# A change to a kernel

A Trainium2 kernel in raw Bass. Each change is traced through the code before it is run; then its result is given, and at the end why.

## The inputs

From the reference program:

~~~python
D_MODEL = 1024
BATCH = 1
SEQ = 256
DEPTH = 2
EPS = 1e-6
ROPE_THETA = 10000.0
MIX_WIDTH = 1024
RET_HEADS = 4
RET_HEAD_DIM = 128
RET_WIDTH = RET_HEADS * RET_HEAD_DIM
RET_CHUNK = 128
HGRN_HEADS = 4
HGRN_DK = 128
HGRN_DV = 128
HGRN_WIDTH = HGRN_HEADS * HGRN_DK
HGRN_CHUNK = 64
AB_IN = 4 * RET_WIDTH + 4 * HGRN_WIDTH
SB_HEADS = 4
SB_HEAD_DIM = 128
SB_WIDTH = SB_HEADS * SB_HEAD_DIM
DIFF_HEADS = 4
DIFF_QK_DIM = 64
DIFF_V_DIM = 128
DIFF_WIDTH = DIFF_HEADS * DIFF_V_DIM
CD_IN = 3 * SB_WIDTH + 3 * DIFF_WIDTH
Q_BLOCK = 128
N_GROUPS = 4
EXPERTS_PER_GROUP = 8
N_EXPERTS = N_GROUPS * EXPERTS_PER_GROUP
TOP_K = 2
EXPERT_FF = 512
ROW_BLOCK = 256
kernel_name = "hybrid_ret_hgrn2_stickbreak_diffattn_hiermoe"
F32 = jnp.float32
~~~

The reference program's inputs, by name, type and shape:

~~~text
x: float32 [1, 256, 1024]
positions: int32 [1, 256]
norm_mix: float32 [2, 1024]
norm_ffn: float32 [2, 1024]
w_in_ab: float32 [1, 1024, 4096]
w_out_ab: float32 [1, 1024, 1024]
ret_gnorm: float32 [1, 4, 128]
hgrn_lb_logits: float32 [3, 512]
hgrn_onorm: float32 [1, 4, 128]
w_in_cd: float32 [1, 1024, 3072]
w_out_cd: float32 [1, 1024, 1024]
diff_qnorm: float32 [1, 64]
diff_knorm: float32 [1, 64]
diff_lam_q1: float32 [1, 64]
diff_lam_k1: float32 [1, 64]
diff_lam_q2: float32 [1, 64]
diff_lam_k2: float32 [1, 64]
diff_subln: float32 [1, 128]
router_group_w: float32 [2, 1024, 4]
router_group_b: float32 [2, 4]
router_expert_w: float32 [2, 1024, 32]
router_expert_b: float32 [2, 32]
w_gate: float32 [2, 32, 1024, 512]
w_up: float32 [2, 32, 1024, 512]
w_down: float32 [2, 32, 512, 1024]
~~~

## The kernel

This version passes the check below. Parts that the changes do not touch are left out, as marked.

~~~python
from contextlib import ExitStack
import math
import numpy as np
import concourse.bass as bass
from concourse import mybir
ALU = mybir.AluOpType
ACT = mybir.ActivationFunctionType
F32 = mybir.dt.float32
I32 = mybir.dt.int32
AX = mybir.AxisListType.X
P = 128
SEQ = 256
D = 1024
LOG_EXP = "natural_log_exp_and_others"
TC = SEQ // P
KC = D // P
HEADS = 4
HD = 128
# ... lines 19 to 23 left out
N_GROUPS = 4
PER_GROUP = 8
N_EXPERTS = N_GROUPS * PER_GROUP
FF = 512
FC = FF // P
TILE = 4
SLOTS = P // TILE
QUADS = N_EXPERTS // TILE
OVER_ROUNDS = SEQ // SLOTS - 1
FIRST_CONSTS = 2 * KC + P + 96
KEPT_CONSTS = FIRST_CONSTS + 2 * P + 32 + N_EXPERTS + 2 * 36
N_SMALL = 2
TABLES = ((("lbt", (3, HEADS)), ("gcol", (KC,)), ("rw", (KC, 36))),
          (("dg", (2, 64)), ("dlam", (4, 64)), ("subln", (HD,)), ("gcol", (KC,)), ("rw", (KC, 36))))
RING = 6
WIDE = 6
UNIT = 4096
HALF = UNIT // 2
UNITS_IN = (8, 6)
UNITS_OUT = 2
PLACES_IN = ((0, 1, 2, 3, 4, 5, 0, 1), (4, 5, 0, 1, 2, 3))
# ... lines 45 to 53 left out
BIG = 1e30
LAM_INIT = 0.8 - 0.6 * math.exp(-0.3 * 1)
TWO_PI_HI = 6.28125
TWO_PI_LO = 2 * math.pi - 6.28125
ROUND = 1.5 * 2.0 ** 23
# ... lines 59 to 64 stand in the diff
OUT_BANK = (4, 0)
X_BANK = (0, 4)
MIX_BANKS = ((0, 2), (6, 4))
# ... lines 68 to 70 left out
def shape_constants():
# ... lines 72 to 93 left out
    where, at = {}, 0
# ... lines 95 to 97 left out
    return np.ascontiguousarray(np.concatenate([a.astype(np.float32) for a in parts.values()], 1)), where
class InTurn:
    def __init__(self, eng, sem, base=0):
        self.eng, self.sem, self.base, self.n = eng, sem, base, 0
    def __call__(self, instruction):
        self.n += 1
        instruction.then_inc(self.sem, 1)
        self.eng.wait_ge(self.sem, self.base + self.n)
def build(nc, t, where, const_width, stop_after=4):
    with ExitStack() as ctx:
        def sb(name, shape, dt=F32):
            return ctx.enter_context(nc.sbuf_tensor(name, shape, dt))
# ... lines 110 to 115 left out
        mixed = sb("mixed", [P, TC, D])
        small = sb("small", [P, 96])
        pos_i = sb("pos_i", [P, TC], I32)
        rope_kept = sb("rope_kept", [P, 2, TC, 32])
        psum = ctx.enter_context(nc.psum_tensor("psum", [P, 8, 512], F32))
# ... lines 121 to 130 left out
        hT = part("last", KC * SEQ, "p (c t) -> p c t", c=KC)
# ... lines 132 to 138 left out
        def const(name):
            a, b = where[name]
            if b <= KEPT_CONSTS:
                return consts[:, a:b]
            tables, start = (masks0, KEPT_CONSTS) if b <= LAYER1_CONSTS else (masks1, LAYER1_CONSTS)
            return tables[:, a - start:b - start]
        gain_cols = const("gain_cols").rearrange("p (l c) -> p l c", l=2)
        rb = const("router_b").rearrange("p (l n) -> p l n", l=2)
        ident, before = const("ident"), const("before")
# ... lines 148 to 180 left out
        sel = sb("sel", [P, TC, P])[:, :, :]
        selw = sb("selw", [P, TC, P])[:, :, :]
        spread = sb("spread", [P, TC, P])[:, :, :]
        sig = sb("sig", [P, FF])[:, :]
# ... lines 185 to 190 stand in the diff
        wtab = sb("wtab", [P, TC, N_EXPERTS + TILE])[:, :, :]
        picked = sb("picked", [P, TC, N_EXPERTS])[:, :, :]
        xT = mixed[:, 0, :].rearrange("p (c s) -> p c s", c=KC)
        act_h = mixed[:, 1, 0:FF].rearrange("p (c s) -> p c s", c=FC)
        actT = mixed[:, 1, FF:2 * FF].rearrange("p (c s) -> p c s", c=FC)
        lbw = sb("lbw", [P, 4, HEADS])
        tables = [part(f"final{l}", sum(math.prod(shape) for _, shape in TABLES[l])) for l in range(2)]
        def table(l, wanted, names="abc"):
            at = 0
            for name, shape in TABLES[l]:
                if name == wanted:
                    v = tables[l][:, at:at + math.prod(shape)]
# ... lines 203 to 207 left out
        lbt, dg, dlam, subln = table(0, "lbt"), table(1, "dg"), table(1, "dlam"), table(1, "subln")
        gcol, rw = [[table(l, name) for l in range(2)] for name in ("gcol", "rw")]
        over_i = sb("over_i", [P, 2], I32)
        names = ["small_landed", "tables_landed", "sums_started", "begin_landed", "gather_begun", "xT_begun", "half_landed", "x_first_landed", "x_second_landed", "first_landed", "pos_landed", "lb_landed", "masks0_landed", "masks_landed", "consts_landed", "filler_ready", "gain_landed", "gain_used", "unit_used", "stored",
                 "act_turn", "dve_turn", "rope_args", "rope_ready", "pos_ready",
                 "squares", "normed", "x_start_turned", "hT_first", "hT_second", "hT_third", "diag_ready", "row_done", "f_scaled", "q_scaled", "lb_in", "lb_exp",
# ... lines 214 to 223 stand in the diff
        unit_landed = [sem(f"unit_landed{i}") for i in range(RING + WIDE)]
        over_landed = {(l, i): sem(f"over{l}_landed{i}") for l in range(2) for i in range(OVER_BUFFERS)}
        MOE_NAMES = ["sel_ready", "gathered", "xT_ready", "sig_ready", "act_ready",
# ... lines 227 to 237 left out
        def moe_base(layer):
            return unit_base(layer) + UNITS_IN[layer] + UNITS_OUT
# ... lines 240 to 264 left out
        def and_wait(eng, instruction, signal, value):
            instruction.then_inc(signal, 1)
            eng.wait_ge(signal, value)
# ... lines 268 to 271 left out
        def flat(a):
            return a.rearrange("p a b -> p (a b)")
# ... lines 274 to 276 left out
        def _(sp):
# ... lines 278 to 313 left out
            for b, signal in enumerate((S["begin_landed"], unit_landed[unit_place(0, 0)])):
                sp.dma_start(slot(0, 0)[:, b * HALF:(b + 1) * HALF], t["w_in"][0, :, b * HALF:(b + 1) * HALF]).then_inc(signal, 16)
# ... lines 316 to 322 left out
            for which, name in enumerate(("ret_gnorm", "hgrn_onorm")):
                sp.dma_start(retg[:, which, :], t[name].rearrange("a h d -> a (h d)").broadcast_to([P, GROUP_W])).then_inc(
                    S["small_landed"], 16)
            for layer in range(2):
                base = unit_base(layer)
                if layer == 1:
                    for n in range(4):
                        load_in(layer, n)
                    sp.wait_ge(S["unit_used"], last_use(0, RING + WIDE - 1))
                    sp.dma_start(tables[1], t["tables1"]).then_inc(S["tables_landed"], 16)
                    sp.wait_ge(S["gain_used"], 1)
                    sp.wait_ge(S["unit_used"], last_use(0, RING + WIDE - 2))
                sp.dma_start(gain[:, :], t["norm_ffn"][layer:layer + 1, :].broadcast_to([P, D])).then_inc(S["gain_landed"], 16)
                for n in range(4, UNITS_IN[layer]):
                    load_in(layer, n)
                if layer == 1:
                    sp.wait_ge(S["finished"], 2 * TC)
# ... lines 340 to 342 left out
                mb = moe_base(layer)
                for u in range(TILE):
                    load_expert_unit(layer, u)
                sp.wait_ge(S["gated"], 2 + layer)
                if layer == 1:
# ... lines 348 to 358 stand in the diff
                        load_expert_unit(layer, u)
                    elif u % 2 == 0:
                        load_pair(layer, u)
                sp.wait_ge(S["route_ready"], layer + 1)
                count = sp.value_load(over_i[0:1, layer:layer + 1], min_val=0, max_val=SEQ)
                with sp.If(count > SLOTS):
                    sp.wait_ge(S["unit_used"], mb + n_moe)
# ... lines 366 to 384 left out
            for b in range(2):
                for tc in range(TC):
                    cols = slice(b * 512, (b + 1) * 512)
                    sp.wait_ge(S["finished"], 4 + 2 * b + tc + 1)
                    sp.dma_start(out[:, tc, cols], x[:, tc, cols]).then_inc(S["stored"], 16)
            sp.wait_ge(S["stored"], 16 * 2 * TC)
        ACC, GATE, UP, YB = 0, 4, 5, 6
        def wait_matrices(eng, layer, rnd, i, matrices):
            if isinstance(rnd, int):
                eng.wait_ge(S["unit_used"], i * PER_QUAD + (moe_base(layer) + matrices * TILE))
# ... lines 395 to 409 left out
        def moe_pe(pe, layer, over, rnd):
# ... lines 411 to 441 left out
            def matrix(i, matrix, out, inp, rows, width, halfway=lambda: None, quarterway=lambda: None):
# ... lines 443 to 448 left out
                for c in range(rows - per if last else rows):
# ... lines 450 to 457 left out
                    for n in range(width // 512):
                        for e in range(TILE):
# ... lines 460 to 462 left out
                            unit, at = (units[c // per], (e * per + c % per) * width) if quartered else (units[e], c * width)
# ... lines 464 to 483 left out
            def quad(i, last=False):
                first = not over and i == 0
# ... lines 486 to 518 left out
            def last_half(n):
# ... lines 520 to 523 left out
                for e in range(TILE):
                    slots = slice(e * SLOTS, (e + 1) * SLOTS)
                    at = n * HALF + e * 512
# ... lines 527 to 585 left out
        def moe_dve(dve, layer, over, rnd, after_one_hots=None):
# ... lines 587 to 631 left out
        def add_experts(dve, layer):
            for n in range(2):
                for tc in range(TC):
                    part_ = x[:, tc, 512 * n:512 * (n + 1)]
                    dve.wait_ge(M[layer]["spread_done"], 2 * n + tc + 1)
                    nc.vector.tensor_copy(part_, psum[:, ACC + 2 * tc + n, :]).then_inc(S["finished"], 1)
# ... lines 638 to 648 left out
        def take_root(act, turn):
            col, count = ROOTS[len(roots_taken)]
            roots_taken.append(col)
            act.wait_ge(S["root_in"], len(roots_taken))
            y = small[:, 64:64 + count]
            turn(nc.scalar.activation(y, small[:, col:col + count], ACT.Ln))
# ... lines 655 to 669 stand in the diff
                if layer == 0:
                    pe.wait_ge(S[("x_first_landed", "x_second_landed")[tc]], 16)
                else:
                    pe.wait_ge(S["finished"], 2 * half + tc + 1)
                for c in range(4 * half, 4 * half + 4):
# ... lines 675 to 693 left out
        def begin_dve(dve, turn, layer):
# ... lines 695 to 697 left out
            gained(dve, layer, 0, 0, KC).then_inc(S["hT_first"], 1)
            dve.wait_ge(S["x_start_turned"], TC * layer + 2)
            gained(dve, layer, 1, KC // 2, KC).then_inc(S["hT_third"], 1)
# ... lines 701 to 705 left out
            dve.wait_ge(S["row_done"], layer + 1)
            turn(nc.vector.tensor_copy(inv_row, psum[:, 5, 0:SEQ]))
        def by_row(dst, banks):
# ... lines 709 to 717 stand in the diff
        def keep_xT(layer, tc, halves, copy):
# ... lines 719 to 724 stand in the diff
                    from_c = 4 * OUT_ORDER[layer][half] + c
                    mm = pe.transpose(psum[:, MIX_BANKS[layer][half] + c // 2, (c % 2) * SEQ + tc * P:(c % 2) * SEQ + (tc + 1) * P],
                                      mixed[:, tc, from_c * P:(from_c + 1) * P], ident)
            mm.then_inc(S["mix_turned"], 1)
        def mixT(half):
            return hT[:, 4:8, :] if half else y_sb.rearrange("p (c t) -> p c t", c=4)
# ... lines 731 to 734 left out
        def _(pe):
            def project(layer, n, meanwhile=None):
# ... lines 737 to 753 left out
                mm.then_inc(S["unit_used"], 1)
            def project_first(meanwhile):
                w = slot(0, 0).rearrange("p (c n) -> p c n", c=KC)
                def some(m, chunks):
# ... lines 758 to 770 left out
                mm.then_inc(S["unit_used"], 1)
            def wait_hT(layer, first):
# ... lines 773 to 777 left out
            def inverse_row(layer):
# ... lines 779 to 781 left out
                pe.matmul(psum[:, 5, 0:SEQ], ones[:, 0:P], flat(diag), start=True, stop=True).then_inc(S["row_done"], 1)
# ... lines 783 to 785 left out
            def attend(bank, hd, s, v):
                cols = slice(hd * HD, (hd + 1) * HD)
# ... lines 788 to 797 left out
            def turn_half(layer, half):
                pe.wait_ge(S["gated"], 2 * layer + half + 1)
                if layer == 0:
                    pe.wait_ge(proj_used[half], 4)
                else:
                    pe.wait_ge(S["diff_aT"], HEADS)
                turn_mixed(pe, layer, half)
            def project_out(layer, meanwhile):
                for half in range(2):
# ... lines 807 to 838 stand in the diff
                pe.wait_ge(S["picked_ready"], layer + 1)
                both = picked.rearrange("p c e -> p (c e)")
                pe.matmul(psum[:, 5, 0:64], before, both, start=True, stop=False, skip_group_check=True)
                mm = pe.matmul(psum[:, 5, 32:64], ones[:, 0:P], picked[:, 0, :], start=False, stop=True, skip_group_check=True)
                mm.then_inc(S["ranks_done"], 1)
                pe.matmul(psum[:, 4, 0:32], ones[:, 0:P], picked[:, 0, :], start=True, stop=False)
                mm = pe.matmul(psum[:, 4, 0:32], ones[:, 0:P], picked[:, 1, :], start=False, stop=True)
                mm.then_inc(S["ranks_done"], 1)
# ... lines 847 to 862 left out
            def scores_hgrn(hd):
                pe.wait_ge(S["near_ready"], 1)
                bank = next_scores()
                def at(t):
# ... lines 867 to 871 left out
                for width, x_level in reversed(list(zip(LEVELS, levels))):
                    for lo in range(0, SEQ, 2 * width):
                        mid = lo + width
                        cols = at(mid) if width < P else P
# ... lines 876 to 957 left out
            def stick_attend():
                pe.wait_ge(S["val_ready"], 4)
                pe.wait_ge(S["stick_a"], HEADS)
                for hd in range(HEADS):
                    cols = slice(hd * HD, (hd + 1) * HD)
                    at = (hd % 2) * SEQ
# ... lines 964 to 993 left out
        def _(act):
# ... lines 995 to 1001 left out
            def keep_turned(dst, n):
                act.wait_ge(S["turned"], n)
                nc.scalar.copy(dst.rearrange("p (b a) t -> p b (a t)", b=2), psum[:, 6:8, :]).then_inc(S["turned_sb"], 1)
            def keep_first_half(layer):
                act.wait_ge(S["mix_turned"], 2 * layer + 1)
                keep_mixT(layer, 0, nc.scalar.copy).then_inc(S["mixT_ready"], 1)
# ... lines 1008 to 1019 stand in the diff
                act.wait_ge(S["top_diff"], layer + 1)
                nc.scalar.activation(rt[:, 8:10], rt[:, 8:10], ACT.Exp).then_inc(S["top_exp"], 1)
                nc.scalar.preload_act_table(ACT.Sigmoid)
# ... lines 1023 to 1027 left out
            def keep_values(dst, g, ready):
                wait_projected(act, g + 1)
                scaled(flat(dst), g, ACT.Copy).then_inc(S["val_ready"], 1)
                act.wait_ge(S["val_ready"], ready)
                nc.scalar.copy(small[0:1, 61:62], small[0:1, 60:61]).then_inc(proj_used[g % 2], 1)
# ... lines 1033 to 1039 left out
            nc.scalar.activation(lbt[:, :, :], lbt[:, :, :], ACT.Exp).then_inc(S["lb_exp"], 1)
# ... lines 1041 to 1049 left out
            nc.scalar.activation(flat(near_q), tmp, ACT.Exp).then_inc(S["mid_exp"], 1)
            for i, x_level in enumerate(levels):
                act.wait_ge(S["level_in"], i + 1)
                nc.scalar.activation(flat(x_level), flat(x_level), ACT.Exp).then_inc(S["level_exp"], 1)
            act.wait_ge(S["q_scaled"], 1)
            nc.scalar.activation(flat(q2T), flat(qT), ACT.Sigmoid).then_inc(S["q_sig"], 1)
# ... lines 1056 to 1061 left out
            nc.scalar.activation(tmp, flat(psum[:, 6:8, :]), ACT.Square).then_inc(S["sq_out"], 1)
# ... lines 1063 to 1095 left out
            def diff_exp(hd):
                act.wait_ge(S["diff_max"], hd + 1)
                s = dss[:, hd % 2]
                at = 16 * (hd % 2)
                for tc, cols in enumerate((slice(0, P), slice(P, TRI))):
                    for c in range(2):
                        j = at + 2 * tc + c
                        ins = nc.scalar.activation(s[:, c, cols], s[:, c, cols], ACT.Exp, scale=-1.0, bias=small[:, 8 + j:9 + j],
                                                   accum_out=small[:, 12 + j:13 + j])
                ins.then_inc(S["diff_exp"], 1)
            def diff_keep(hd):
                act.wait_ge(S["diff_turned"], hd + 1)
                nc.scalar.copy(diff_aT[:, hd, :], psum[:, TURN_BANKS[hd], 0:TRI]).then_inc(S["diff_aT"], 1)
# ... lines 1109 to 1113 left out
            nc.scalar.activation(small[:, 40:42], small[:, 40:42], ACT.Exp).then_inc(S["lam_exp"], 1)
# ... lines 1115 to 1132 left out
            nc.scalar.activation(tmp1, flat(psum[:, 0:2, :]), ACT.Square).then_inc(S["sq_out"], 1)
# ... lines 1134 to 1143 left out
        @block.gpsimd
        def _(pool):
            nc.gpsimd.memset(flat(spread), 0.0).then_inc(S["filler_ready"], 1)
# ... lines 1147 to 1158 stand in the diff
            V = nc.vector
# ... lines 1160 to 1178 stand in the diff
                n = GROUP_W // width
                x1, x2 = src[:, :, :, 0:half], src[:, :, :, half:width]
                for_all = lambda tab: tab.unsqueeze(2).broadcast_to([P, TC, n, half])
                c, s = for_all(cols[:, 1]), for_all(cols[:, 0])
                turn(V.tensor_tensor(t1, x1, c, ALU.mult))
                turn(V.tensor_tensor(t2, x2, s, ALU.mult))
                turn(V.tensor_tensor(dst[:, :, :, 0:half], t1, t2, ALU.subtract))
                turn(V.tensor_tensor(t1, x2, c, ALU.mult))
                turn(V.tensor_tensor(t2, x1, s, ALU.mult))
                return V.tensor_tensor(dst[:, :, :, half:width], t1, t2, ALU.add)
            def gain_router(l):
                V.tensor_tensor(rw[l], rw[l], gcol[l].unsqueeze(2).broadcast_to([P, KC, 36]), ALU.mult).then_inc(S["router_ready"], 1)
            def inverse_rms(squares, col, count, width):
                r = small[:, col:col + count]
                turn(V.tensor_reduce(r, squares, AX, ALU.add))
                inverse_root(dve, V.tensor_scalar(r, r, 1.0 / width, EPS, ALU.mult, ALU.add), turn, col, count)
                return r
            def route(layer):
                def r3(at, n):
# ... lines 1198 to 1247 stand in the diff
                                            ALU.add, ALU.mult))
            def largest_count(layer):
                sc = rt[:, 18:19]
                dve.wait_ge(S["ranks_done"], 2 * layer + 2)
                turn(V.tensor_reduce(sc[:, 0:1], psum[:, 4, 0:32], AX, ALU.max))
                and_wait(dve, V.tensor_copy(over_i[:, layer:layer + 1], sc[:, 0:1]), S["route_ready"], layer + 1)
            def gates(layer):
                def r3(at, n):
                    return rt[:, at:at + TC * n].rearrange("p (c n) -> p c n", c=TC)
# ... lines 1257 to 1262 stand in the diff
                dve.wait_ge(S["top_exp"], layer + 1)
                turn(V.tensor_scalar(w1, rt[:, 8:10], 1.0, None, ALU.add))
                turn(V.reciprocal(w1, w1))
                turn(V.tensor_tensor(w1, w1, pg, ALU.mult))
                turn(V.tensor_tensor(w2, w1, rt[:, 8:10], ALU.mult))
# ... lines 1268 to 1273 left out
            def take_over_rounds(layer):
                with dve.If(dve.value_load(over_i[0:1, layer:layer + 1], min_val=0, max_val=SEQ) > SLOTS):
                    with dve.Fori(0, OVER_ROUNDS) as r:
                        m = M[layer]
                        V.tensor_scalar(rank[:, :, :], rank[:, :, :], -float(SLOTS), None, ALU.add).then_inc(m["round_done"], 1)
# ... lines 1279 to 1291 left out
            and_wait(dve, V.tensor_scalar(sin_t, sin_t, 3.14159, -3.14159, ALU.min, ALU.max), S["rope_args"], 1)
# ... lines 1293 to 1296 left out
            and_wait(dve, V.tensor_tensor(lbt[:, :, :], lbt[:, :, :], lb4.unsqueeze(1).broadcast_to([P, 3, HEADS]), ALU.subtract),
# ... lines 1298 to 1316 left out
            for hd in range(HEADS):
                cols = slice(hd * SEQ, (hd + 1) * SEQ)
# ... lines 1319 to 1353 left out
            def rope_ret(g, col):
                wait_projected(dve, g + 1)
                t12 = tmp.rearrange("p (a c h d) -> p a c h d", a=2, c=TC, h=HEADS)
                and_wait(dve, rope_by_head(heads(proj(g)), heads(mixed[:, :, col:col + GROUP_W]), HD, rope[:, :, :, 0:64],
                                           t12[:, 0], t12[:, 1]), S["roped"], g - 1)
                V.memset(small[:, 4:5], 0.0).then_inc(proj_used[g % 2], 1)
# ... lines 1360 to 1362 left out
            def silu_gate(g, dst):
# ... lines 1364 to 1367 left out
                and_wait(dve, r, proj_used[g % 2], 4)
            def gated_norm(which, bank, col):
# ... lines 1370 to 1373 left out
                and_wait(dve, V.tensor_tensor(heads(out), o, r.rearrange("p (c h) -> p c h", c=TC).unsqueeze(3)
# ... lines 1375 to 1387 left out
            mask(2, st2[:, 2, :], const("causal_scale"))
            for hd in range(HEADS):
                if hd >= 2:
                    dve.wait_ge(S["pv_done"], hd - 1)
                mask(3 + hd, st[:, hd % 2, :], decay(hd))
            mask(7, st2[:, 3, :], const("causal_scale"))
            dve.wait_ge(S["small_landed"], 16 * N_SMALL)
            gain_router(0)
            gated_norm(0, 6, 0)
            silu_gate(6, flat(kT))
            gate_it(0, kT, 0)
            gated_norm(1, 4, GROUP_W)
            silu_gate(7, flat(qT))
# ... lines 1401 to 1411 left out
            def stick_in(hd):
# ... lines 1413 to 1418 left out
                and_wait(dve, V.scalar_tensor_tensor(sbe, z, -1.0, z, ALU.mult, ALU.max), S["stick_abs"], hd + 1)
            def stick_l(hd):
                dve.wait_ge(S["stick_log"], hd + 1)
                and_wait(dve, V.scalar_tensor_tensor(sbl, sbz[:, hd % 2, :], 0.0, sbe, ALU.max, ALU.add), S["stick_l"], hd + 1)
            def stick_out(hd):
                dve.wait_ge(S["stick_r"], hd + 1)
                and_wait(dve, V.tensor_tensor(sta[:, hd, :], sbz[:, hd % 2, :], psum[:, 5, 0:TRI], ALU.subtract),
                         S["stick_arg"], hd + 1)
            def qk_norm_rope(n):
# ... lines 1428 to 1430 left out
                r3 = r.rearrange("p (c n) -> p c n", c=TC)
# ... lines 1432 to 1434 left out
                and_wait(dve, V.tensor_tensor(y, by(proj(g)), r.rearrange("p (c n) -> p c n", c=TC).unsqueeze(3)
# ... lines 1436 to 1439 left out
                and_wait(dve, rope_by_head(y, by(mixed[:, :, n * GROUP_W:(n + 1) * GROUP_W]), 64, rope_kept,
                                           t12[:, 0], t12[:, 1]), S["roped"], 3 + n)
            def diff_in(hd):
# ... lines 1443 to 1447 left out
                at = 8 + 16 * (hd % 2)
                V.tensor_reduce(small[:, at:at + 2], s[:, :, 0:P], AX, ALU.min)
                V.tensor_reduce(small[:, at + 2:at + 4], s[:, :, P:TRI], AX, ALU.min).then_inc(S["diff_max"], 1)
            def diff_out(hd):
# ... lines 1452 to 1455 left out
                at = 12 + 16 * (hd % 2)
# ... lines 1457 to 1519 left out
def laid_out(inputs):
    put = {n: np.ascontiguousarray(inputs[n]) for n in PARAMS}
    w_in, w_out = [], []
    for layer, pair in enumerate(("ab", "cd")):
# ... lines 1524 to 1526 left out
        for half in OUT_ORDER[layer]:
# ... lines 1528 to 1545 left out
    by_row = lambda a: a.reshape(KC, P, -1).transpose(1, 0, 2).reshape(P, -1)
    for l in range(2):
        tables = {
            "lbt": inputs["hgrn_lb_logits"].reshape(3, HEADS, P).transpose(2, 0, 1).reshape(P, -1),
            "dg": np.concatenate([every(inputs["diff_qnorm"]), every(inputs["diff_knorm"])], 1),
            "dlam": np.concatenate([every(inputs["diff_lam_" + n]) for n in ("q1", "k1", "q2", "k2")], 1),
            "subln": every(inputs["diff_subln"]),
            "gcol": by_row(inputs["norm_ffn"][l]),
            "rw": by_row(np.concatenate([inputs["router_group_w"][l], inputs["router_expert_w"][l]], 1)),
        }
        put[f"tables{l}"] = np.concatenate([tables[name] for name, _ in TABLES[l]], 1)
    put["positions"] = inputs["positions"].reshape(TC, P).T
    return {f"in_{n}": np.ascontiguousarray(a) for n, a in put.items()}
def kernel(**inputs):
    import concourse.bacc as bacc
    from concourse.bass_utils import run_bass_kernel_spmd
# ... lines 1562 to 1575 left out
~~~

## The check

Each version is built for the chip and then run in the instruction-level simulator with its race detector on. The run must end, and the outputs must be finite and agree with the reference within bounds. A version can fail by a data race, a semaphore race, a deadlock, NaN or inf, wrong values, a read of memory that it has not written, or a refusal by the build. The simulator fills memory that was never written with NaN and refuses most reads of bytes that still belong to an earlier tile.

## Change 1, to the kernel above

~~~diff
--- before.py
+++ after.py
@@ -59,6 +59,8 @@
 F_FLOOR = math.exp(-10.0)
 SCALE = HD ** -0.5
 SCALE_DIFF = 64 ** -0.5
+ADDS = 3
+SQUARES = (2, 5, 7, 10)
 TRI = 384
 BLOCKS = ((5, 4, 0, 1, 2, 6, 3, 7), (3, 4, 0, 1, 5, 2))
 OUT_ORDER = ((0, 1), (1, 0))
@@ -185,6 +187,7 @@
         y_sb = sb("y_sb", [P, D])[:, :]
         near_k = by_head(y_sb)
         rt = mixed[:, 1, 0:FF]
+        by_logit = mixed[:, 0, 0:SEQ]
         diag = sel
         inv_row = flat_pair(selw)
         rank = sb("rank", [P, TC, N_EXPERTS + TILE])[:, :, :]
@@ -214,10 +217,10 @@
                  "f_sig", "f_ready", "f_log", "cum_ready", "q_sig", "mid_in", "mid_exp", "level_in", "level_exp", "near_ready",
                  "levels_ready", "scores_done", "st_ready", "pv_done", "sq_out", "out_used",
                  "roped", "turned", "turned_sb", "val_ready", "gate_sig", "gated", "mix_turned", "mixT_ready",
-                 "out_first", "added", "finished",
+                 "out_first", "out_second", "added", "finished",
                  "stick_abs", "stick_log", "stick_l", "stick_r", "stick_arg", "stick_a",
                  "diff_in", "diff_max", "diff_exp", "diff_a", "diff_turned", "diff_aT", "lam_dot", "lam_exp",
-                 "logits_done", "group_max", "group_exp", "top_diff", "top_exp", "picked_ready", "ranks_done",
+                 "strips", "strips_kept", "last_strips_kept", "scored", "group_ready", "group_steps", "logits_done", "group_max", "group_exp", "top_diff", "top_exp", "picked_ready", "ranks_done",
                  "route_ready", "norm_sq", "root_in", "root_out", "router_ready", "x_turned", "xT_first", "xT_second", "xT_third"]
         S = {n: sem(n) for n in names}
         proj_used = [sem(f"proj_used{i}") for i in range(2)]
@@ -348,11 +351,11 @@
                     sp.wait_ge(S["mix_turned"], 4)
                 for u in (8, 9, 10, 11, 4, 5):
                     load_expert_unit(layer, u)
-                sp.wait_ge(S["logits_done"], layer + 1)
+                sp.wait_ge(S["strips"], TC * (layer + 1))
                 sp.wait_ge(S["normed"], TC * (layer + 1))
                 load_expert_unit(layer, 6)
                 sp.wait_ge(S["sums_started"], layer + 1)
-                sp.wait_ge(S["squares"], TC * (2 * layer + 2))
+                sp.wait_ge(S["squares"], SQUARES[2 * layer + 1])
                 load_expert_unit(layer, 7)
                 for u in range(RING + WIDE, n_moe):
                     if u not in PAIRED:
@@ -655,15 +658,22 @@
             nc.scalar.activation(y, y, ACT.Exp, scale=-0.5).then_inc(S["root_out"], 1)
         def square(act, n, tc):
             if n % 2 == 1:
-                act.wait_ge(S["added"], (n - 1) + tc + 1)
+                act.wait_ge(S["added"], ADDS * (n // 2) + tc + 1)
             elif n == 0:
                 act.wait_ge(S[("x_first_landed", "x_second_landed")[tc]], 16)
             else:
                 act.wait_ge(S["finished"], TC + tc + 1)
             nc.scalar.activation(mixed[:, tc, :], x[:, tc, :], ACT.Square,
                                  accum_out=small[:, tc:tc + 1]).then_inc(S["squares"], 1)
+        def square_half(act, layer, half):
+            act.wait_ge(S["added"], ADDS * layer + half + 2)
+            cols = slice(512 * half, 512 * (half + 1))
+            nc.scalar.activation(mixed[:, 1, cols], x[:, 1, cols], ACT.Square,
+                                 accum_out=small[:, (1, 7)[half]:(2, 8)[half]]).then_inc(S["squares"], 1)
         def norm_root(dve, turn, n):
-            dve.wait_ge(S["squares"], TC * (n + 1))
+            dve.wait_ge(S["squares"], SQUARES[n])
+            if n % 2 == 1:
+                turn(nc.vector.tensor_tensor(small[:, 1:2], small[:, 1:2], small[:, 7:8], ALU.add))
             inverse_root(dve, nc.vector.tensor_scalar(small[:, 2:4], small[:, 0:2], 1.0 / D, EPS, ALU.mult, ALU.add), turn, 2, 2)
         def turn_x_start(pe, layer, tc):
             for half in range(2):
@@ -709,9 +719,9 @@
             return nc.vector.tensor_tensor(dst.rearrange("p (h t) -> p h t", t=SEQ),
                                            flat(banks).rearrange("p (h t) -> p h t", t=SEQ),
                                            inv_row.unsqueeze(1).broadcast_to([P, HEADS, SEQ]), ALU.mult)
-        def turn_x(pe, layer, tc):
-            pe.wait_ge(S["added"], TC * layer + tc + 1)
-            for c in range(KC):
+        def turn_x(pe, layer, tc, half=None):
+            pe.wait_ge(S["added"], ADDS * layer + (1 if tc == 0 else 2 + half))
+            for c in range(KC) if half is None else range(4 * half, 4 * half + 4):
                 mm = pe.transpose(psum[:, X_BANK[layer] + 2 * tc + c // 4, (c % 4) * P:(c % 4 + 1) * P],
                                   x[:, tc, c * P:(c + 1) * P], ident)
             mm.then_inc(S["x_turned"], 1)
@@ -719,6 +729,8 @@
             b = X_BANK[layer] + 2 * tc + halves.start
             return copy(hT[:, 4 * halves.start:4 * halves.stop, tc * P:(tc + 1) * P],
                         psum[:, b:b + halves.stop - halves.start, :].rearrange("p b (c t) -> p (b c) t", t=P))
+        def keep_strips(tc, copy):
+            return copy(by_logit[0:100, tc * P:(tc + 1) * P], psum[0:100, 4 + tc, 0:P])
         def turn_mixed(pe, layer, half):
             for tc in range(TC):
                 for c in range(4):
@@ -807,32 +819,52 @@
                     pe.wait_ge(S["mixT_ready"], 2 * layer + half + 1)
                     wait_unit(pe, layer, UNITS_IN[layer] + half)
                     w = slot(layer, UNITS_IN[layer] + half).rearrange("p (c n) -> p c n", c=4)
-                    for tc in range(TC):
+                    def out(tc, c, n):
+                        return pe.matmul(psum[:, OUT_BANK[layer] + 2 * tc + n, :], mixT(half)[:, c, tc * P:(tc + 1) * P],
+                                         w[:, c, 512 * n:512 * (n + 1)], start=half == 0 and c == 0,
+                                         stop=half == 1 and c == 3)
+                    for tc in range(TC if half == 0 else 1):
                         for c in range(4):
                             for n in range(2):
-                                mm = pe.matmul(psum[:, OUT_BANK[layer] + 2 * tc + n, :], mixT(half)[:, c, tc * P:(tc + 1) * P],
-                                               w[:, c, 512 * n:512 * (n + 1)], start=half == 0 and c == 0,
-                                               stop=half == 1 and c == 3)
+                                mm = out(tc, c, n)
                             for step in meanwhile.get((half, tc, c), ()):
                                 step()
-                            if (half, tc, c) == (1, 1, 1):
-                                turn_x(pe, layer, 0)
-                        if half == 1 and tc == 0:
-                            mm.then_inc(S["out_first"], 1)
+                    if half == 1:
+                        mm.then_inc(S["out_first"], 1)
+                        for c in range(4):
+                            mm = out(1, c, 0)
+                        mm.then_inc(S["out_second"], 1)
+                        turn_x(pe, layer, 0)
+                        for c in range(2):
+                            out(1, c, 1)
+                        turn_x(pe, layer, 1, 0)
+                        for c in range(2, 4):
+                            mm = out(1, c, 1)
                     mm.then_inc(S["unit_used"], 1)
             def route_and_experts(layer):
+                def strips(tc, chunks):
+                    for c in chunks:
+                        at = 64 * (c % 2)
+                        mm = pe.matmul(psum[at:at + 36, 4 + tc, 0:P], rw[layer][:, c, :], hT[:, c, tc * P:(tc + 1) * P],
+                                       start=c < 2, stop=c >= KC - 2)
+                    return mm
                 def logits(tc):
-                    for c in range(KC):
-                        mm = pe.matmul(psum[:, 4, tc * 36:(tc + 1) * 36], hT[:, c, tc * P:(tc + 1) * P],
-                                       rw[layer][:, c, :], start=c == 0, stop=c == KC - 1)
+                    for at in (0, 64):
+                        mm = pe.matmul(psum[:, 4 + tc, SEQ:SEQ + 36], by_logit[at:at + 36, tc * P:(tc + 1) * P],
+                                       ident[at:at + 36, at:at + 36], start=at == 0, stop=at == 64)
                     return mm
                 pe.wait_ge(S["router_ready"], layer + 1)
                 pe.wait_ge(S["xT_first"], layer + 1)
+                strips(0, range(KC)).then_inc(S["strips"], 1)
+                turn_x(pe, layer, 1, 1)
+                pe.wait_ge(S["xT_second"], layer + 1)
+                strips(1, range(KC // 2))
+                pe.wait_ge(S["strips_kept"], layer + 1)
                 logits(0)
-                turn_x(pe, layer, 1)
+                pe.wait_ge(S["xT_third"], layer + 1)
+                strips(1, range(KC // 2, KC)).then_inc(S["strips"], 1)
                 start_sums(pe, layer, (0,))
-                pe.wait_ge(S["xT_second"], layer + 1)
-                pe.wait_ge(S["xT_third"], layer + 1)
+                pe.wait_ge(S["last_strips_kept"], layer + 1)
                 logits(1).then_inc(S["logits_done"], 1)
                 start_sums(pe, layer, (1, 2, 3)).then_inc(S["sums_started"], 1)
                 keep_busy(pe, 5, 7, ident, consts[:, 0:SEQ])
@@ -1008,12 +1040,15 @@
             def finish_mixer(layer):
                 nc.scalar.preload_act_table_set(LOG_EXP)
                 square(act, 2 * layer + 1, 0)
-                act.wait_ge(S["x_turned"], TC * layer + 1)
+                act.wait_ge(S["x_turned"], ADDS * layer + 1)
                 keep_xT(layer, 0, slice(0, 2), nc.scalar.copy).then_inc(S["xT_first"], 1)
-                square(act, 2 * layer + 1, 1)
-                act.wait_ge(S["x_turned"], TC * layer + 2)
-                keep_xT(layer, 1, slice(0, 1), nc.scalar.copy).then_inc(S["xT_second"], 1)
+                for half, signal in enumerate(("xT_second", "xT_third")):
+                    square_half(act, layer, half)
+                    act.wait_ge(S["x_turned"], ADDS * layer + 2 + half)
+                    keep_xT(layer, 1, slice(half, half + 1), nc.scalar.copy).then_inc(S[signal], 1)
                 take_root(act, turn)
+                act.wait_ge(S["strips"], TC * layer + 2)
+                keep_strips(1, nc.scalar.copy).then_inc(S["last_strips_kept"], 1)
             def route(layer):
                 act.wait_ge(S["group_max"], layer + 1)
                 nc.scalar.activation(rt[:, 0:8], rt[:, 0:8], ACT.Exp).then_inc(S["group_exp"], 1)
@@ -1147,12 +1182,35 @@
             for layer in range(2):
                 pool.wait_ge(S["gain_landed"], 16 * (layer + 1))
                 for tc in range(TC):
-                    pool.wait_ge(S["added"], 2 * layer + tc + 1)
+                    pool.wait_ge(S["added"], ADDS * layer + (1, 3)[tc])
                     nc.gpsimd.tensor_tensor(
                         h[:, tc].rearrange("p c q -> p q c"), x[:, tc, :].rearrange("p (q c) -> p q c", c=KC),
                         gain[:, :].rearrange("p (q c) -> p q c", c=KC), ALU.mult).then_inc(S["normed"], 1)
                 pool.wait_ge(S["normed"], TC * (layer + 1))
                 nc.gpsimd.memset(small[:, 62 + layer:63 + layer], 0.0).then_inc(S["gain_used"], 1)
+                g4 = lambda at: rt[:, at:at + 8].rearrange("p (c n) -> p c n", c=TC)
+                scores = rt[:, 64:136].rearrange("p (c n) -> p c n", c=TC)[:, :, 0:4]
+                gl, hot, gm, sc = g4(0), g4(160), g4(24), g4(32)
+                step = InTurn(pool, S["group_steps"], 6 * layer)
+                T = nc.gpsimd.tensor_tensor
+                by_token = nc.gpsimd.tensor_scalar
+                def largest(out, values):
+                    for some, source in (((0, 1), values), ((2, 3), out)):
+                        for tc in range(TC):
+                            a, b = (values[:, tc, i:i + 1] for i in some)
+                            r = by_token(out[:, tc], source[:, tc], a, b, ALU.max, ALU.max)
+                        step(r)
+                pool.wait_ge(S["scored"], layer + 1)
+                largest(gm, scores)
+                T(gl, scores, gm, ALU.subtract).then_inc(S["group_max"], 1)
+                for tc in range(TC):
+                    r = by_token(hot[:, tc], scores[:, tc], gm[:, tc, 0:1], None, ALU.is_equal)
+                step(r)
+                step(T(hot, hot, const("falling")[:, 0:4].unsqueeze(1).broadcast_to([P, TC, 4]), ALU.mult))
+                largest(sc, hot)
+                for tc in range(TC):
+                    r = by_token(hot[:, tc], hot[:, tc], sc[:, tc, 0:1], None, ALU.is_equal)
+                r.then_inc(S["group_ready"], 1)
         @block.vector
         def _(dve):
             turn = InTurn(dve, S["dve_turn"])
@@ -1160,19 +1218,17 @@
             def finish_mixer(layer):
                 dve.wait_ge(S["mix_turned"], 2 * layer + 2)
                 keep_mixT(layer, 1, V.tensor_copy).then_inc(S["mixT_ready"], 1)
-                for tc in range(TC):
-                    if tc == 0:
-                        dve.wait_ge(S["out_first"], layer + 1)
-                    else:
-                        dve.wait_ge(S["unit_used"], moe_base(layer))
-                    V.tensor_tensor(x[:, tc, :], x[:, tc, :], flat(psum[:, OUT_BANK[layer] + 2 * tc:OUT_BANK[layer] + 2 * tc + 2, :]),
-                                    ALU.add).then_inc(S["added"], 1)
-                    if tc == 0:
-                        V.memset(wtab.rearrange("p c e -> p (c e)"), 0.0)
-                        V.memset(rank.rearrange("p c e -> p (c e)"), 0.0)
-                dve.wait_ge(S["added"], 2 * layer + 2)
-                dve.wait_ge(S["x_turned"], TC * layer + 2)
-                keep_xT(layer, 1, slice(1, 2), V.tensor_copy).then_inc(S["xT_third"], 1)
+                sums = lambda tc: flat(psum[:, OUT_BANK[layer] + 2 * tc:OUT_BANK[layer] + 2 * tc + 2, :])
+                dve.wait_ge(S["out_first"], layer + 1)
+                V.tensor_tensor(x[:, 0, :], x[:, 0, :], sums(0), ALU.add).then_inc(S["added"], 1)
+                V.memset(wtab.rearrange("p c e -> p (c e)"), 0.0)
+                V.memset(rank.rearrange("p c e -> p (c e)"), 0.0)
+                dve.wait_ge(S["out_second"], layer + 1)
+                V.tensor_tensor(x[:, 1, 0:512], x[:, 1, 0:512], sums(1)[:, 0:512], ALU.add).then_inc(S["added"], 1)
+                dve.wait_ge(S["unit_used"], moe_base(layer))
+                V.tensor_tensor(x[:, 1, 512:D], x[:, 1, 512:D], sums(1)[:, 512:D], ALU.add).then_inc(S["added"], 1)
+                dve.wait_ge(S["strips"], TC * layer + 1)
+                keep_strips(0, V.tensor_copy).then_inc(S["strips_kept"], 1)
                 norm_root(dve, turn, 2 * layer + 1)
             def rope_by_head(src, dst, width, cols, t1, t2):
                 half = width // 2
@@ -1198,50 +1254,34 @@
                     return rt[:, at:at + TC * n].rearrange("p (c n) -> p c n", c=TC)
                 def over(a, n):
                     return a.unsqueeze(2).broadcast_to([P, TC, n])
-                logits, gm, gs = r3(64, 36), rt[:, 10:12], rt[:, 12:14]
-                g_hot, e_in, s32, hot1, hot2 = r3(160, 4), r3(192, 32), r3(256, 32), r3(320, 32), r3(384, 32)
-                m1, m2, sc, pg = rt[:, 14:16], rt[:, 16:18], rt[:, 18:20], rt[:, 20:22]
-                w1, w2 = rt[:, 22:24], rt[:, 24:26]
-                gl = r3(0, 4)
+                logits = r3(64, 36)
+                hot1, s32, hot2 = r3(320, 32), r3(256, 32), r3(384, 32)
+                by_group = lambda a: a.rearrange("p c (g e) -> p c g e", g=N_GROUPS)
+                of_group = lambda at: rt[:, at:at + 8].rearrange("p (c g) -> p c g", c=TC)
+                over8 = lambda a: a.unsqueeze(3).broadcast_to([P, TC, N_GROUPS, PER_GROUP])
+                top1, top2, first = of_group(448), of_group(456), of_group(464)
+                falling = const("falling")[:, 0:PER_GROUP].unsqueeze(1).broadcast_to([P, TC * N_GROUPS, PER_GROUP])
+                in_rows = lambda a: a.rearrange("p c (g e) -> p (c g) e", g=N_GROUPS)
                 dve.wait_ge(S["logits_done"], layer + 1)
                 for tc in range(TC):
-                    r = V.scalar_tensor_tensor(logits[:, tc], psum[:, 4, 36 * tc:36 * (tc + 1)], small[:, 2 + tc:3 + tc],
+                    r = V.scalar_tensor_tensor(logits[:, tc], psum[:, 4 + tc, SEQ:SEQ + 36], small[:, 2 + tc:3 + tc],
                                                rb[:, layer, :], ALU.mult, ALU.add)
-                turn(r)
-                turn(V.tensor_reduce(gm, logits[:, :, 0:4], AX, ALU.max))
-                V.tensor_tensor(gl, logits[:, :, 0:4], over(gm, 4), ALU.subtract).then_inc(S["group_max"], 1)
-                falling = const("falling").unsqueeze(1).broadcast_to([P, TC, 32])
-                def one(a, tc):
-                    return a[:, tc:tc + 1]
-                def first_at(hot, values, top, n):
-                    for tc in range(TC):
-                        r = V.scalar_tensor_tensor(hot[:, tc], values[:, tc], one(top, tc), falling[:, tc, 0:n],
-                                                   ALU.is_equal, ALU.mult)
-                    turn(r)
-                    turn(V.tensor_reduce(sc, hot, AX, ALU.max))
-                first_at(g_hot, logits[:, :, 0:4], gm, 4)
-                for tc in range(TC):
-                    r = V.tensor_scalar(g_hot[:, tc], g_hot[:, tc], one(sc, tc), -1.0, ALU.is_equal, ALU.add)
-                turn(r)
-                by_group = e_in.rearrange("p c (g e) -> p c g e", g=N_GROUPS)
-                for tc in range(TC):
-                    r = V.scalar_tensor_tensor(by_group[:, tc], g_hot[:, tc, :].unsqueeze(2).broadcast_to([P, N_GROUPS, PER_GROUP]),
-                                               BIG, logits[:, tc, 4:36].rearrange("p (g e) -> p g e", g=N_GROUPS),
-                                               ALU.mult, ALU.add)
-                turn(r)
-                turn(V.tensor_reduce(m1, e_in, AX, ALU.max))
-                first_at(hot2, e_in, m1, 32)
-                for tc in range(TC):
-                    r = V.tensor_scalar(hot1[:, tc], hot2[:, tc], one(sc, tc), None, ALU.is_equal)
-                turn(r)
-                turn(V.scalar_tensor_tensor(s32, hot1, -BIG, e_in, ALU.mult, ALU.add))
-                turn(V.tensor_reduce(m2, s32, AX, ALU.max))
-                first_at(hot2, s32, m2, 32)
-                for tc in range(TC):
-                    r = V.scalar_tensor_tensor(picked[:, tc], hot2[:, tc], one(sc, tc), hot1[:, tc], ALU.is_equal, ALU.add)
-                r.then_inc(S["picked_ready"], 1)
-                V.tensor_tensor(rt[:, 8:10], m2, m1, ALU.subtract).then_inc(S["top_diff"], 1)
-                dve.wait_ge(S["picked_ready"], layer + 1)
+                and_wait(dve, r, S["scored"], layer + 1)
+                scores = logits[:, :, 4:36]
+                def best(hot, values, top):
+                    turn(V.tensor_reduce(top, by_group(values), AX, ALU.max))
+                    turn(V.tensor_tensor(by_group(hot), by_group(values), over8(top), ALU.is_equal))
+                    turn(V.tensor_tensor(in_rows(hot), in_rows(hot), falling, ALU.mult))
+                    turn(V.tensor_reduce(first, by_group(hot), AX, ALU.max))
+                    return V.tensor_tensor(by_group(hot), by_group(hot), over8(first), ALU.is_equal)
+                turn(best(hot1, scores, top1))
+                turn(V.scalar_tensor_tensor(s32, hot1, -BIG, scores, ALU.mult, ALU.add))
+                turn(best(hot2, s32, top2))
+                turn(V.tensor_tensor(hot2, hot1, hot2, ALU.add))
+                dve.wait_ge(S["group_ready"], layer + 1)
+                and_wait(dve, V.tensor_tensor(by_group(picked), by_group(hot2), over8(of_group(160)), ALU.mult),
+                         S["picked_ready"], layer + 1)
+                turn(V.tensor_tensor(by_group(hot1), by_group(hot1), over8(of_group(160)), ALU.mult))
                 turn(V.tensor_tensor(hot2, picked, hot1, ALU.subtract))
                 dve.wait_ge(S["ranks_done"], 2 * layer + 1)
                 turn(V.scalar_tensor_tensor(rank[:, :, 0:32], psum[:, 5, 0:64].rearrange("p (c n) -> p c n", c=TC), 1.0, picked,
@@ -1257,6 +1297,9 @@
                 largest_count(layer)
                 gl, gs, pg, w1, w2 = r3(0, 4), rt[:, 12:14], rt[:, 20:22], rt[:, 22:24], rt[:, 24:26]
                 hot1, hot2 = r3(320, 32), r3(384, 32)
+                turn(V.tensor_tensor(r3(456, 4), r3(456, 4), r3(448, 4), ALU.subtract))
+                turn(V.tensor_tensor(r3(456, 4), r3(456, 4), r3(160, 4), ALU.mult))
+                V.tensor_reduce(rt[:, 8:10], r3(456, 4), AX, ALU.add).then_inc(S["top_diff"], 1)
                 dve.wait_ge(S["group_exp"], layer + 1)
                 turn(V.tensor_reduce(gs, gl, AX, ALU.add))
                 turn(V.reciprocal(pg, gs))
~~~

### Trace

1. The hunks, in order.
- Constants: ADDS = 3 and SQUARES = (2, 5, 7, 10).
- Buffers: `by_logit = mixed[:, 0, 0:SEQ]`.
- Names: out_second, strips, strips_kept, last_strips_kept, scored, group_ready, group_steps.
- SP: units 6 and 7 wait on strips and squares.
- `square`, `square_half`, `norm_root`: row block 1 squared in halves, sums in small columns 1 and 7.
- `turn_x`: optional half. `keep_strips`: PSUM banks 4 and 5 to `by_logit`.
- `project_out`: last row block ordered by bank.
- `route_and_experts`: transposed router products, then transposed back at columns 256:292.
- ACT `finish_mixer`: halves and last strips.
- Pool: group choice in rt 0:8, 24:40 and 160:168.
- DVE `finish_mixer`, `route`, `gates`: split adds, top two in every group, late top_diff.

2. Counts. `added` gains three per layer: block 0, then two halves of block 1. Layer 0 gives 1, 2, 3 and layer 1 gives 4, 5, 6. `square` for odd n waits 3*(n//2)+1, so 1 and 4. `square_half` waits 2, 3 and 5, 6. `turn_x` waits 1, 2, 3 and 4, 5, 6. Pool waits offsets (1, 3). Squares run 2, then 2+3 = 5, then 7, then 10, as in SQUARES. Three `turn_x` calls per layer match the ACT waits 1, 2, 3 and 4, 5, 6. These agree.

3. Output projection. Layer 0 has sums in banks 4..7. After block 0, PE signals out_first and does `out(1, c, 0)` in bank 6, while DVE reads banks 4 and 5. After out_second it writes bank 7 while DVE reads only bank 6. The last add waits `unit_used`. Layer 1 has the same split over banks 2 and 3. The half-0 loop still starts all four banks, and half 1 visits every (tc, c, n) once: 8 + 4 + 2 + 2 products. Callers' `meanwhile` entries at (1, 1, c) would be dropped; those callers are left out.

4. Does an early `keep_xT` overwrite the moving mixT? For half 1, mixT is `hT[:, 4:8, :]`. Block 0's copy writes tokens 0:128, whose reads ended before `turn_x(pe, layer, 0)`. The first half of block 1 writes hT chunks 0:4 only, while PE still reads chunks 4:8. Chunks 4:8 for tokens 128:256 are written after the third turn, which follows every `out`. No overlap.

5. Bank reuse by turns. In layer 0, x turns use banks 0,1 then 2 then 3; mixed turns there were consumed before mixT_ready. Layer 1 uses 4,5 then 6 then 7. ACT reads bank 2 or 6 while PE writes 3 or 7. These are different banks.

6. Strips. Even c goes to partitions 0:36 and odd c to 64:100. Starts are c = 0 and 1; stops are c = 6 and 7. By the Trainium skill's PSUM page, `first_mm` clears only quadrants written: 0 and 1 for the first, 2 and 3 for the second. Neither start destroys the other's sum. In block 1 the two groups stay open in bank 5 while `logits(0)` starts in bank 4, another bank. Strips into bank 4 come after xT_first, and block 0's add (layer 0) or copy (layer 1) has ended by then.

7. Does `psum[0:100, 4 + tc, 0:P]` read unwritten partitions 36:64? In layer 0 the output projection wrote banks 4 and 5 on all 128 partitions; in layer 1 the x turns did. The data there is stale but finite, and rows 36:64 of `by_logit` are never used. It closes.

8. `by_logit` ownership. ACT squares block 0 into `mixed[:, 0, :]` before its xT_first copy; PE waits xT_first, and DVE waits strips. ACT's queue is strict FIFO, so the square is over before DVE writes tokens 0:128. ACT itself writes 128:256. PE waits strips_kept and last_strips_kept before the respective products.

9. Turning back: `by_logit[at:at+36, ...]` times `ident[at:at+36, at:at+36]` gives [token, 36]; starting partitions 0 and 64 are legal row positions. Adding both restores the eight chunks' sum. The two products use different row tiles and one bank, accumulate at once, and have no wait between them. The Trainium skill's PSUM page warns that writes from different row tiles into one bank and quadrant can collide on silicon. Whether the simulator's check covers PE against PE is not shown. This stays a risk.

10. Who touches bank 5 while DVE reads block 1's logits at 256:292? PE goes on to `start_sums` in banks 1..3, then `keep_busy(pe, 5, 7, ident, consts[:, 0:SEQ])`. Its definition is left out: either 5 or 7 may be the bank. If 5, its columns 0:256 miss the logits but share the bank with a DVE read, a conflict that the old layout in bank 4 did not have. If 7, nothing meets. The printed lines do not decide it.

11. Deadlock in the chain. PE strips(0) needs xT_first; then turn (1,1) needs the third add, whose unit_used has been given. DVE keeps strips 0, then waits for all squares. ACT squares half 1 after that same add, copies both halves, takes the root after DVE's root_in, and keeps the last strips after strips reaches 2L+2. PE gives that count without needing the root. The chain ends.

12. SP unit 6 formerly followed the last hT read in `logits`. The last read of hT is now the strips product that gives count 2L+2, so the new wait covers it. Unit 7 retains sums_started and all squares.

13. Pool. `largest` makes max(v_i, v0, v1), then adds v2 and v3, so every column holds the maximum. Steps: 2 + 1 + 1 + 2 = 6, matching base `6 * layer`. All operands are SBUF. Pool reads rt 64:136 after `scored` and writes 0:8, 24:40, 160:168. DVE meanwhile writes 256:472, which is disjoint. ACT's exponential waits group_max and Pool does not return to `gl`.

14. DVE `best` picks the first maximum of each group. Shapes are [P, 2, 4, 8], three free dimensions, which `tensor_tensor` takes. The product with falling uses merged (c g) rows on the contiguous hot. Removing hot1 with -BIG and repeating gives the second. Multiplying by the chosen group gives the two picked experts; hot1 is masked too, and hot2 becomes their difference. group_ready orders the Pool data. top1 and top2 at 448 and 456 survive to `gates`.

15. `gates` forms top2-top1, masks, reduces to rt 8:10 and signals top_diff before waiting on group_exp and top_exp. ACT does group_exp first, then waits top_diff, so no cycle appears there. w2 at 24:26 reuses Pool's gm after group_ready. Whether DVE waits for an ACT expert step before `gates` is in left-out lines.

16. `norm_root` adds column 7 to column 1 under a turn before the scaling. For layer 1 the column is rewritten by ACT. Column 7 lies below the diff statistics that begin at 8.

17. Weighing. No certain fault appears in the printed lines. The riskiest new access is the block 1 logits in bank 5 beside `keep_busy`, whose bank is unseen; next come the two row tiles in `logits`. The strips access, where new memory is reused most, closes with `pe.wait_ge(S["strips_kept"], layer + 1)` and `pe.wait_ge(S["last_strips_kept"], layer + 1)`. The forecast is a pass, with a bank conflict as the main alternative.

Verdict before the run: it passes the check (chance of passing: 66 in 100).

### Result

The version failed with a data race.

~~~text
PsumBankConflict: PSUM bank conflict (core 0): PE WRITE(psum) and the earlier PE WRITE(psum) both use PSUM bank 4, partitions 0-31, and nothing orders them: the earlier instruction is PE instruction #381 and engine PE is only synchronized with PE instructions through #372. PSUM collision: two Tensor Engine matmuls from different row tiles (stationary operands at SBUF partitions 0 and 64, tiling mode 64x128) write the same PSUM bank quadrant (partitions 0-127 and 0-127) without ordering. The PE array runs different row tiles of one tiling mode concurrently; on trn2 this is NRT error 1004 (PSUM_COLLISION) at 4 or more fp32 columns per matmul and silently wrong sums at 1-2 columns.
Prior Instruction I-1055 :  PE Matmult wait:S[strips_kept]>=1 out=[dt.float32@psum_set+2304:[[4096, 128], [1, 36]]] in=[dt.float32@consts_set+16:[[632, 36], [1, 36]], dt.float32@mixed_set:[[2048, 36], [1, 128]]] start_tensor_calc=True stop_tensor_calc=False tile_size=(64, 128) tile_position=(0, 0) 
Current Instruction I-1056 :  PE Matmult out=[dt.float32@psum_set+2304:[[4096, 128], [1, 36]]] in=[dt.float32@consts_set+40528:[[632, 36], [1, 36]], dt.float32@mixed_set+131072:[[2048, 36], [1, 128]]] start_tensor_calc=False stop_tensor_calc=True tile_size=(64, 128) tile_position=(64, 0) 
~~~

## Trying a fix

Step 9 of the trace foresaw this. The stationary `by_logit` slices at partitions 0 and 64, mode 64x128, are I-1055 and I-1056, both writing bank 4. The repair must put both products on one row tile. The possible bank 5 clash of step 10 is ruled out too, by keeping both blocks' logits in bank 4.

~~~diff
--- before.py
+++ after.py
@@ -851,6 +851,6 @@
                 def logits(tc):
                     for at in (0, 64):
-                        mm = pe.matmul(psum[:, 4 + tc, SEQ:SEQ + 36], by_logit[at:at + 36, tc * P:(tc + 1) * P],
-                                       ident[at:at + 36, at:at + 36], start=at == 0, stop=at == 64)
+                        mm = pe.matmul(psum[:, 4, SEQ + 36 * tc:SEQ + 36 * (tc + 1)], by_logit[0:100, tc * P:(tc + 1) * P],
+                                       ident[0:100, at:at + 36], start=at == 0, stop=at == 64)
                     return mm
                 pe.wait_ge(S["router_ready"], layer + 1)
@@ -1265,5 +1265,5 @@
                 dve.wait_ge(S["logits_done"], layer + 1)
                 for tc in range(TC):
-                    r = V.scalar_tensor_tensor(logits[:, tc], psum[:, 4 + tc, SEQ:SEQ + 36], small[:, 2 + tc:3 + tc],
+                    r = V.scalar_tensor_tensor(logits[:, tc], psum[:, 4, SEQ + 36 * tc:SEQ + 36 * (tc + 1)], small[:, 2 + tc:3 + tc],
                                                rb[:, layer, :], ALU.mult, ALU.add)
                 and_wait(dve, r, S["scored"], layer + 1)
~~~

Both products now contract partitions 0:100 on one full row tile, so queue order suffices. `ident[0:100, 0:36]` and `ident[0:100, 64:100]` pick the two strip sums; rows 36:64 are copied, finite and multiplied by zero. Columns 256:292 and 292:328 of bank 4 are disjoint, the first group is closed before the second starts, and DVE reads after `logits_done`. No count changes. The remaining risk is a later fault hidden in the Pool group choice or `gates`. Chance of passing: 77 in 100.

The patched version passed the check.

The run confirms that two products on one full row tile pass (the patched version was not run on a chip). It cures the fault and adds no wait. One row tile was not the only repair, though the try says that it must be: a semaphore wait between the two products would also have ordered them. The sum now relies on stale rows 36:64 being finite. Moving block 1's logits to bank 4 guesses at the left-out `keep_busy` and gives up the separate banks.

## Why change 1 failed

The Trainium skill's PSUM page gives the rule: different row tiles may not access one PSUM bank at the same time, and software must order them. Error 1004 was measured at 4 or more fp32 columns, so at 36 columns a chip would be harmed too. Before the change, `logits` used full 128-row operands, so there was no second row tile and queue order was enough.

The trace in hindsight. Step 9 reached the exact pair and cited the page's warning, then left it open: "Whether the simulator's check covers PE against PE is not shown. This stays a risk." Step 17 then said "No certain fault appears in the printed lines" and ranked `keep_busy` above it. Both matmuls, their start partitions, the shared bank, 36 columns and the absence of a wait are all printed. The page states the collision as a hardware error that software must prevent, and the check fails a version for a data race, so the finding should have decided a forecast of failure.

The second suspicion, step 10's bank 5 beside `keep_busy`, stays undecided by the printed lines. The failing run's message names bank 4, and the patched version reads block 1's logits from bank 4 as well.

The recounted values in steps 2, 3 and 13 hold.

To carry over. When a change brings in matmuls whose stationary operands start at different row groups, check whether they write the same PSUM bank and quadrant with no semaphore wait between them. Program order on TensorE does not make that safe across row tiles of one tiling mode, even within one accumulation group.
